# A change to a kernel

A Trainium2 kernel in raw Bass. Each change is traced through the code before it is run; then its result is given, and at the end why.

## The inputs

From the reference program:

~~~python
D_MODEL = 1024
BATCH = 1
SEQ = 256
DEPTH = 2
CTX_LEN = 256
GRID_W = 64
N_EVEN = (DEPTH + 1) // 2
N_ODD = DEPTH // 2
EPS = 1e-6
MLA_HEADS = 8
QK_NOPE = 64
QK_ROPE = 32
QK_HEAD = QK_NOPE + QK_ROPE
V_HEAD = 64
Q_LORA = 384
KV_LORA = 256
ROPE_BASE = 10000.0
Q_BLOCK = 128
FNET_GROUPS = 4
FNET_GROUP_W = 128
FNET_W = FNET_GROUPS * FNET_GROUP_W
CONF_GROUPS = 4
CONF_W = 512
CONF_WIDTH = 31
SC_W = 512
SC_WIDTH = 3
D_FF = -(-8 * D_MODEL // (3 * 256)) * 256
EVEN_KV_END = Q_LORA + KV_LORA + QK_ROPE
EVEN_IN = EVEN_KV_END + FNET_W
EVEN_MIX = MLA_HEADS * V_HEAD + FNET_W
ODD_IN = 2 * CONF_W + 3 * SC_W
ODD_MIX = CONF_W + SC_W
DEPTH_2 = 1
N_MIXERS = 2
N_MOD = 6
NORM_EPS = 1e-6
NA_HEADS = 16
NA_HEAD_DIM = D_MODEL // NA_HEADS
NA_WIN_H = 8
NA_WIN_W = 16
HY_FILTER_WIDTH = 64
HY_EMB_DIM = 33
HY_BANDS = (HY_EMB_DIM - 1) // 2
HY_SHORT_WIDTH = 3
HY_DECAY_TARGET = 1e-2
HY_SHORT_DECAY_PCT = 0.3
HY_LONG_DECAY_PCT = 1.5
D_FF_2 = 2816
FFN_CONV_WIDTH = 3
def setup_inputs(seed=0):
    out = dict(first_inputs(seed))
    for name, value in second_inputs(seed + 1).items():
        if name != "x":
            out[name + "_2"] = value
    return out
def setup_inputs(seed=0):
    import zlib
    import numpy as np
    out = dict(_drawn_inputs(seed))
    spreads = {}
    factors = {'ctx': 4.611,
     'a_q_ln_g': 8.0,
     'a_kv_ln_g': 8.0,
     'a_w_uq': 2.678,
     'a_w_uk': 2.957,
     'a_q_norm_g': 8.0,
     'a_k_norm_g': 8.0,
     'b_conf_dw_b': 8.0,
     'b_conf_ln_g': 7.388,
     'b_conf_ln_b': 8.0,
     'l0_norm1_2': 8.0,
     'l0_na_q_gain_2': 8.0,
     'l0_na_k_gain_2': 8.0,
     'l0_na_rpb_2': 8.0,
     'l0_ffn_conv_b_2': 31.669,
     'l0_norm2_2': 8.0}
    for name, (base, spread) in spreads.items():
        noise = np.random.default_rng([zlib.crc32(name.encode()), seed]).standard_normal(out[name].shape)
        drawn = base * np.exp(spread * noise) if base else spread * noise
        out[name] = jnp.asarray(drawn.astype(out[name].dtype))
    for name, factor in factors.items():
        out[name] = (out[name] * factor).astype(out[name].dtype)
    return out
~~~

## The kernel

This version passes the check below. Parts that the changes do not touch are left out, as marked.

~~~python
import math
from contextlib import ExitStack
import numpy as np
import concourse.bass as bass
from concourse import mybir
P = 128
D = 1024
KT = D // P
T = 256
F_FF = 2816
FT = F_FF // P
EPS = 1e-6
LAYERS = 3
MODS = 6 * KT
MLA_H, NOPE, ROPE_D, QK, VH = 8, 64, 32, 96, 64
QL_T, KVL_T, FN_T = 3, 2, 4
CONF_K, SC_K, CG = 31, 3, 4
NA_H, NA_D, GRID_W, WIN = 16, 64, 64, 16
ROWS = T // GRID_W
# ... lines 20 to 22 left out
BLK = KT * P
RING = 6
AGRP = 4
# ... lines 26 to 45 left out
N_A = LAYERS * MODS
# ... lines 47 to 84 left out
    out, at = {}, 0
    for name, n in sizes:
        out[name] = (at, at + n)
        at += n
    return out, at
PARAMS, N_PARAMS = columns([
    ("c", LAYERS * KT * 2), ("ada_b", LAYERS * MODS), ("norm1", LAYERS * KT), ("norm2", LAYERS * KT),
    ("q_ln", QL_T), ("kv_ln", KVL_T), ("q_norm", 1), ("k_norm", 1), ("k_nope", 1),
    ("conf_dw", CG * CONF_K), ("conf_b", CG), ("ln_g", CG), ("ln_b", CG), ("sc_dw", CG * SC_K),
    ("na_q", 1), ("na_k", 1), ("ff_conv", FT * 4)])
N_SELECT = 142
CONSTS, N_CONSTS = columns([
    ("ident", P), ("ones", 1), ("of_pair", 2), ("of_rope", MLA_H), ("of_query", 1), ("of_cond", 2), ("cos", T),
    ("sin", T), ("dft_c", 2 * P), ("dft_n", 2 * 2 * T), ("mask", GRID_W)])
# ... lines 99 to 106 stand in the diff
    t = np.zeros((P, N_CONSTS), np.float32)
    def put(name, a):
        c0, _ = CONSTS[name]
        t[:a.shape[0], c0:c0 + a.shape[1]] = a
    put("ident", np.eye(P))
    put("ones", np.ones((P, 1)))
    row = np.arange(P)[:, None]
    put("of_pair", (row // NA_D == np.arange(2)).astype(np.float32))
    put("of_rope", np.repeat((row >= NOPE) & (row < QK), MLA_H, axis=1).astype(np.float32))
    put("of_query", (row < QK).astype(np.float32))
    put("of_cond", (row % 32 == np.arange(2)).astype(np.float32))
    per_axis = ROPE_D // 4
    inv = np.float32(10000.0) ** (-np.arange(per_axis, dtype=np.float32) / np.float32(per_axis))
    n = np.arange(T)
# ... lines 121 to 131 left out
    norm = 1.0 / math.sqrt(T * P)
    both = np.stack([np.cos(w) * norm, -np.sin(w) * norm])
# ... lines 134 to 139 left out
def program(nc, weights, ada, xt_in, ctx1_in, ctx2_in, params_in, consts_in, rpb_in, out_t):
# ... lines 141 to 144 left out
    with ctx:
# ... lines 146 to 185 left out
        bank = [ctx.enter_context(nc.psum_tensor(f"bank{i}", [P, 2 * T], fp)) for i in range(8)]
# ... lines 187 to 240 left out
        cond_copied = sem("cond_row_copied")
# ... lines 242 to 267 left out
        def place_tile(name, b, taken, made=None):
            if made is None:
                made_count[b] += 1
                made = (full[b], made_count[b])
            tiles[name] = (b, made, last_taken[b])
            last_taken[b] = taken
        def used(w):
            return (w_used, w + 1)
        def place_stat(name, b):
            place_tile(("sum", name), b, (root_ready, STAT_ORDER.index(name) + 1))
        def place_norm(n):
            place_stat(("norm", n), 7)
            place_tile(("inv", n), 4 if n == 1 else 5, (tmp_ready, KT * (n + 1)))
        def place_rows(g):
# ... lines 282 to 295 stand in the diff
        place_tile(("inv", "ql"), 6, (ltmp_ready, QL_T))
        place_stat("kv", 7)
        place_tile(("inv", "kv"), 4, (ltmp_ready, QL_T + KVL_T))
        for g in range(FN_T):
            place_tile(("dft1", g), (2, 3, 0, 5)[g], (f1_ready, g + 1))
        for g in range(FN_T):
            place_tile(("dft2", g), 2 + g % 2, (o_lo, g + 1))
        for u in range(8):
            place_tile(("pj", u), u % 2, (unit_ready, u + 1), None if u < 7 else used(W_UK))
        place_stat("mq", 5)
        place_stat("mk", 7)
        for t in range(4):
            place_tile(("v0", t), t, (v_ready, t + 1), None if t < 3 else used(W_UV))
        for h in range(MLA_H):
            place_tile(("inv", "mk", h), 4 + h % 2, (head_ready, h + 1))
# ... lines 311 to 314 left out
        def place_attention(name, heads, at0, o0):
            for n in range(2 * heads):
                place_tile((name, "sc", n), (7, 0, 1, 6)[n % 4], (exp_ready, at0 + n + 1))
                place_tile((name, "tr", n), 2 + n % 2, turned_by(name, at0, n))
            for p in range(heads // 2):
                place_tile((name, "o", p), 4 + p % 2, (o_normed, at0 // 4 + p + 1))
        def place_ffn(layer):
            if layer == 0:
                place_stat(("norm", 5), 4)
# ... lines 324 to 326 left out
            for j in range(KT):
                place_tile(("out", layer, j), j % 4, (x_updated, 2 * KT * layer + j + 1),
# ... lines 329 to 331 left out
                place_rows((24, 27)[layer])
            if layer == 1:
                place_tile(("inv", 5), 6, (tmp_ready, KT * 6))
            for b in range(4):
                place_tile(("acc", layer, b), b, (x_updated, KT * (2 * layer + 1) + 2 * b + 2),
                           used((W_FF0, W_FF1, W_FF2)[layer] + 3 * FT - 1))
            for s in range(2):
                place_tile(("up", layer, s), 4 + s, (ff_mul, FT * (layer + 1) + s + 1), used(-1))
        place_attention("mla", MLA_H, 0, 4)
        place_ffn(0)
        place_norm(3)
        place_rows(25)
        for j in range(N_IN1):
            g = j // 2
# ... lines 346 to 352 stand in the diff
            place_tile(("inv", "conf", half), 5, (cn_ready, half + 1))
        place_ffn(1)
        place_norm(6)
        for j in range(16):
            place_tile(("qk", j), j % 3, (unit_ready, 8 + j + 1), used(W_K2 + j))
            place_stat(("qk", j), 3 + 4 * (j % 2))
            place_tile(("inv", "qk", j), 4 + j % 2, (head_ready, MLA_H + j + 1))
        for half in range(2):
            for t in range(4):
                place_tile(("v2", half, t), ((6, 1, 2, 0), (3, 4, 5, 2))[half][t], (v_ready, 4 + 4 * half + t + 1),
                           used(W_V2 + 4 * half + 3) if t == 3 else None)
        place_attention("na", NA_H, 16, 16)
        place_ffn(2)
        for s in range(2):
            place_tile(("gate", s), 6 + s, (ff_pad, FT), used(-1))
# ... lines 368 to 397 left out
        def _(sp):
            def load_w(w, s):
                if w - RING in WHOLE:
                    sp.wait_ge(w_used, w - RING + 1)
                elif w >= RING:
# ... lines 403 to 405 left out
            def ada_to(n):
                while ada_next[0] < n:
# ... lines 408 to 411 left out
                    else:
# ... lines 413 to 416 left out
                        elif old >= 0:
# ... lines 418 to 442 left out
        def _(pool):
# ... lines 444 to 451 left out
            def add_squares(n):
                v = sq_of(n)
                for k in range(1, POOLED[n]):
                    pool.wait_ge(*squared(n, k))
                    nc.gpsimd.tensor_tensor(v[:, 0, :], v[:, 0, :], v[:, k, :], ADD).then_inc(added, 1)
                    pooled[0] += 1
                    if k + 1 < POOLED[n]:
                        pool.wait_ge(added, pooled[0])
            def mask_bias(h):
                pool.wait_ge(b_loaded[h % BIAS_HOMES], 16 * (h // BIAS_HOMES + 1))
                nc.gpsimd.tensor_tensor(bias_of(h), bias_of(h), cc("mask").unsqueeze(2).broadcast_to([P, GRID_W, DRS]),
                                        ADD).then_inc(bias_ready, 1)
            pooled = [0]
            add_squares(0)
            add_squares(1)
            pool.wait_ge(rope_ready, 1)
# ... lines 468 to 475 stand in the diff
                    continue
                pool.wait_ge(taps_made, m + 1)
                if k > 1:
                    pool.wait_ge(pool_taps, added_to(m - 1))
                first = tap[:, (m - 1) % TAP_RING, :] if k == 1 else cacc[:, g, :]
                nc.gpsimd.tensor_tensor(cacc[:, g, :], first, tap[:, m % TAP_RING, :], ADD).then_inc(pool_taps, 1)
                if k == POOL_K - 1:
                    pool.wait_ge(pool_taps, added_to(m))
                    pool.wait_ge(base_ready, POOL_CONV.index(g) + 1)
                    nc.gpsimd.tensor_tensor(cacc[:, g, :], cacc[:, g, :], ccen[:, g, :], ADD).then_inc(pool_taps, 1)
            add_squares(4)
            add_squares(6)
            pool.wait_ge(s_tab, 16)
            pool.wait_ge(ada_summed, AGRP * sums_before(24))
# ... lines 490 to 502 left out
            add_squares(7)
        @block.scalar
        def _(act):
# ... lines 506 to 515 left out
                    if n not in WHOLE:
                        split_hi(n, n % RING, n // RING + 1)
                    hi_next[0] += 1
            def warm(func):
                act.wait_ge(const_ready, 2)
                nc.scalar.activation(warmed[:], eps[:], func).then_inc(act_seq, 1)
                steps[0] += 1
                act.wait_ge(act_seq, steps[0])
            def root(name, width, bias=eps):
                b = wait_tile(act, ("sum", name))
                c0, c1 = STATS[name]
                nc.scalar.activation(stat[:, c0:c1], b[:, 0:c1 - c0], ACT.Sqrt, bias=bias[:], scale=1.0 / width)\
                    .then_inc(root_ready, 1)
            def ada_copy(g):
                b = wait_tile(act, ("rows", g))
# ... lines 531 to 538 stand in the diff
                src, upd = NORMS[n][0], UPDATES[n]
                if k == 0 and n < 2:
                    act.wait_ge((s_x, s_ctx)[n], 16)
                if k == 0 and n == 5:
                    act.wait_ge(s_ctx, 32)
                if src == "x" and upd:
                    act.wait_ge(x_updated, KT * (upd - 1) + k + 1)
                v = ctxT if src == "c" else xT
                nc.scalar.activation(sq_of(n)[:, k, :], v[:, k, :], ACT.Square)\
                    .then_inc(ctx_sq if n == 5 else sq_ready, 1)
            def norm_root(n):
                act.wait_ge(const_ready, 2)
                root(("norm", n), D)
            def shift(n, k):
                _, c0, col, layer, which = NORMS[n]
                act.wait_ge(tmp_ready, KT * n + k + 1)
                sh = mods[:, layer, 3 * KT * which + k, col:col + 1]
                nc.scalar.activation(h_hi[:, k, c0:c0 + T], tmp[:, k, :], ACT.Identity, bias=sh).then_inc(hhi_ready, 1)
            def norm(n):
                for k in range(KT):
                    shift(n, k)
            def project_out(w0, n):
                for j in range(KT):
                    split_to(w0 + max(j + LEAD, 5))
                    if j:
                        square(n, j - 1)
                    if j in (1, 2, 3, 4) and n == 2:
                        square(5, 2 * j - 2)
# ... lines 567 to 575 stand in the diff
                act.wait_ge(nmax_ready, at0 + n + 1)
                if n >= PROBS:
                    act.wait_ge(full_of((name, "tr", n - PROBS)), tiles[name, "tr", n - PROBS][1][1])
                nc.scalar.activation(prob[:, n % PROBS, :], b[:, :], ACT.Exp, bias=nmax[:, n:n + 1],
                                     scale=query_scale(n), accum_out=rsum[:, n:n + 1]).then_inc(exp_ready, 1)
            def attention(name, heads, at0, o0, query_scale, w_next, begun=0):
                def turned(n):
                    if name == "na" and n % 4 == 3:
                        return
                    b = wait_tile(act, (name, "tr", n))
                    j, e = n // 2, n % 2
                    if j >= 2:
                        act.wait_ge(pv_done, at0 + 2 * (j - 1))
                    nc.scalar.copy(probT[:, j % 2, e, :, :], b[:, :].rearrange("p (k q) -> p k q", k=4))\
# ... lines 590 to 649 left out
                    high(0)
                    hi(7, splits_on)
                    activate(1)
                    if layer == 2:
                        gelu(1)
                    high(1)
                    hi(8, splits_on and more)
                    hi(9, splits_on and more)
                warm(ACT.Silu if layer < 2 else ACT.Gelu)
                for i in range(FT // 2 - (layer == 2)):
                    turn(i, more=layer or i < FT // 2 - 1)
                if layer == 2:
                    turn(FT // 2 - 1, splits_on=False)
                hi_next[0] = w0 + 3 * FT + (LEAD if layer else 2)
# ... lines 664 to 673 stand in the diff
            split_to(1)
            for k in range(4):
                shift(0, k)
            ada_copy(1)
            ada_copy(3)
# ... lines 679 to 684 stand in the diff
            def query_hi(k):
                act.wait_ge(ltmp_ready, k + 1)
                nc.scalar.copy(q_hi[k], tmp[:, 4 + k, :]).then_inc(lhi_ready, 1)
            for j in range(N_IN0):
                if j == 0:
                    for k in range(KT):
                        square(1, k)
                split_to(W_IN0 + j + LEAD)
                if j == 3:
                    norm_root(1)
                if j == 4:
                    act.wait_ge(lat_ready, QL_T)
                    latent_square(1024, work[:, 0:768])
                if j == 5:
                    root("ql", QL_T * P)
# ... lines 700 to 705 left out
                if j == 9:
                    root("kv", KVL_T * P)
# ... lines 708 to 733 left out
            root("mq", 1, eps_q)
            root("mk", QK)
# ... lines 736 to 739 left out
            mq0 = STATS["mq"][0]
# ... lines 741 to 748 left out
            norm_root(3)
            split_to(W_IN1 + 3)
            norm(3)
# ... lines 752 to 767 left out
            for j in range(N_IN1):
# ... lines 769 to 776 left out
                if j == 4:
                    cond_copy(1)
# ... lines 779 to 783 left out
                elif 8 <= j < 16 and j % 2 == 0:
# ... lines 785 to 796 left out
            root(("conf", 0), P)
            split_to(W_OUT1 + 5)
            centred_square(1)
            root(("conf", 1), P)
# ... lines 801 to 815 left out
            norm_root(6)
            norm(6)
# ... lines 818 to 838 left out
        def _(dve):
# ... lines 840 to 872 left out
            def sum_mod_blocks(n):
                for m in range(sums_next[0], sums_next[0] + n):
                    g, s = SUM_GROUPS[m // AGRP], m % AGRP
                    later = g >= N_A // AGRP // LAYERS * 2
                    if s == 0 and g in (SUM_GROUPS[0], 28):
                        dve.wait_ge(cond_copied, 2 * later + 2)
# ... lines 879 to 885 left out
            def invert(name):
                c0, c1 = STATS[name]
                dve.wait_ge(root_ready, STAT_ORDER.index(name) + 1)
                nc.vector.reciprocal(stat[:, c0:c1], stat[:, c0:c1]).then_inc(inv_ready, 1)
            def norm_gain(n):
                src, c0, col, layer, which = NORMS[n]
                m0 = 3 * KT * which
                if n == 1:
                    invert(("norm", 1))
                    dve.wait_ge(s_ctx, 16)
                if n == 5:
                    dve.wait_ge(s_ctx, 32)
                if n not in (0, 1, 5):
                    invert(("norm", n))
                if n == 5:
                    dve.wait_ge(mod_ready, len(ROW_GROUPS))
                else:
                    wait_mods(dve, MOD_GROUPS[n])
                step(nc.vector.scalar_tensor_tensor(
                    out=gain[:], in0=mods[:, layer, m0 + KT:m0 + 2 * KT, col], scalar=1.0,
                    in1=pc("norm2" if which else "norm1", KT * layer, KT), op0=ADD, op1=MUL))
# ... lines 907 to 918 left out
            def norm(n):
                norm_gain(n)
                norm_tiles(n, 0, KT)
            def norm_tiles(n, k0, k1):
                scale(n, k0)
                scale(n, k0 + 1)
                for k in range(k0, k1):
                    if k + 2 < k1:
                        scale(n, k + 2)
                    shift_low(n, k)
# ... lines 929 to 932 left out
            def maximum(name, n):
# ... lines 934 to 948 left out
                else:
                    step(nc.vector.tensor_reduce(nmax[:, n:n + 1], b[:, :], AX.X, ALU.max, negate=True))
                    c = STATS["mq"][0] + row_of(n)
# ... lines 952 to 989 left out
                    if name == "mla":
                        sum_mod_blocks(1)
                if name == "na":
                    turned(2 * heads - 1)
                out_lo(heads // 2 - 2)
                out_normed(heads // 2 - 1)
                out_lo(heads // 2 - 1)
            def project_out(layer, w0):
                wait_mods(dve, 12 * layer + 6)
                for j in range(KT):
                    split_to(w0 + max(j + LEAD, 5))
                    if layer == 1 and j == 6:
                        ada_take(26)
                    b = wait_tile(dve, ("out", layer, j))
# ... lines 1004 to 1011 stand in the diff
                def turn(i, splits_on=True, more=True):
                    def lo(j, on=True):
                        if on:
                            split_lo(3 * 2 * i + (w0 + j), (w0 + j) % RING, 3 * 2 * i + splits_to(w0 + j))
                    def convolve(s):
                        at = PARAMS["ff_conv"][0]
                        nc.vector.tensor_copy(taps[:, s, :], par[:, bass.ds(8 * i + (at + 4 * s), 4)])\
                            .then_inc(dve_seq, 1)
                        dve.wait_ge(dve_seq, 2 * i + (seq[0] + s + 1))
                        dve.wait_ge(ff_pad, 2 * i + (s + 1))
                        nc.vector.tensor_scalar(cv[:, s, 0, :], gpad[:, s, 0:T], taps[:, s, 0:1], None, MUL)\
                            .then_inc(ff_cv, 1)
                        for m in (1, 2):
                            dve.wait_ge(ff_cv, 6 * i + (3 * s + m))
# ... lines 1026 to 1043 left out
                    if layer == 1 and i == 3:
                        norm_gain(5)
# ... lines 1046 to 1100 left out
            invert(("norm", 0))
# ... lines 1102 to 1105 left out
            norm_tiles(0, 0, 4)
# ... lines 1107 to 1111 left out
            norm_tiles(0, 4, KT)
# ... lines 1113 to 1124 left out
            for j in range(N_IN0):
                split_to(W_IN0 + j + LEAD)
                if j == 3:
                    norm_gain(1)
                if j == 5:
                    invert("ql")
# ... lines 1131 to 1135 left out
                if j == 7:
                    dve.wait_ge(hlo_ready, 2 * KT)
                    inv = wait_tile(dve, ("inv", "ql"))
# ... lines 1139 to 1145 left out
                if j == 9:
                    invert("kv")
# ... lines 1148 to 1158 left out
            inv = wait_tile(dve, ("inv", "kv"))
# ... lines 1160 to 1185 left out
            for u in range(4, 8):
# ... lines 1187 to 1190 left out
                for e in range(2):
                    rows = slice(e * NOPE, (e + 1) * NOPE)
                    ins = nc.vector.tensor_scalar(keysT[0:NOPE, 2 * (u - 4) + e, :], b[rows, :], pc("k_nope")[rows, :],
                                                  None, MUL)
                ins.then_inc(unit_ready, 1)
            invert("mq")
            invert("mk")
            sum_mod_blocks(3)
            dve.wait_ge(unit_ready, 8)
            for h in range(MLA_H):
                inv = wait_tile(dve, ("inv", "mk", h))
                dve.wait_ge(rope_placed, h + 1)
                nc.vector.tensor_tensor(keysT[0:QK, h, :], keysT[0:QK, h, :], inv[0:QK, :], MUL).then_inc(head_ready, 1)
                if h in (4, 7):
                    maximum("mla", h // 2 - 2 + h % 2)
                    maximum("mla", h // 2 - 1 + h % 2)
# ... lines 1207 to 1213 stand in the diff
            norm_tiles(3, 0, KT)
            split_to(W_IN1 + 3)
            tap_list = [(g, k) for g in range(CG) if g not in POOL_CONV for k in range(CONF_K)]
            taps_done, tap_seq = [0], {}
            def conv_taps(n):
                for g, k in tap_list[taps_done[0]:taps_done[0] + n]:
                    src = confp[:, g, 1 + k:1 + k + T]
                    wk = pc("conf_dw", CONF_K * g + k)
                    acc = bank[7][:, (k % 2) * T:(k % 2 + 1) * T]
                    if k < 2:
                        if g == tap_list[-1][0]:
                            dve.wait_ge(conv_done, 1)
                        ins = nc.vector.tensor_scalar(acc, src, wk, pc("conf_b", g) if k == 0 else 0.0, MUL, ADD)
                    else:
# ... lines 1228 to 1279 left out
            def conf_normed(half):
                g = 2 * half
                inv = wait_tile(dve, ("inv", "conf", half))
# ... lines 1283 to 1290 left out
            for j in range(N_IN1):
# ... lines 1292 to 1300 left out
                elif 8 <= j < 16 and j % 2:
# ... lines 1302 to 1307 left out
                elif j >= 16:
# ... lines 1309 to 1329 left out
            invert(("conf", 0))
# ... lines 1331 to 1334 left out
            invert(("conf", 1))
# ... lines 1336 to 1343 left out
            norm(4)
            ffn(1)
            norm(6)
            for j in range(17):
# ... lines 1348 to 1357 left out
                if j:
# ... lines 1359 to 1361 left out
                    invert(("qk", i))
# ... lines 1363 to 1371 left out
            norm(7)
            ffn(2)
        @block.tensor
        def _(pe):
# ... lines 1376 to 1383 left out
            def ada_rows(g, ks=range(KT)):
                b = bank[tiles["rows", g][0]]
                home = a_raw if g in RAW_STREAM else vals
                if ks[0] == 0:
                    if row_place(g) < 2:
                        pe.wait_ge(ada_cleared, row_place(g) + 1)
                    write_tile(pe, ("rows", g))
                for k in ks:
                    s, part = k // 2, k % 4
                    if k % 2 == 0:
                        if g in RAW_STREAM:
                            pe.wait_ge(a_loaded[s], 16 * RAW_STREAM.index(g) + 16)
                        else:
                            pe.wait_ge(fourth_loaded[s], 16)
                    ins = nc.tensor.matmul(b[32 * part:32 * part + 2, :], cs[:, g // (MODS // AGRP), k, :],
                                           home[:, s, (k % 2) * 512:(k % 2 + 1) * 512], start=(k < 4), stop=(k >= 4),
                                           tile_position=(0, 32 * part))
                    if k % 2:
                        ins.then_inc(a_used, 1)
# ... lines 1403 to 1407 left out
                                           start=True, stop=True)
                ins.then_inc(ada_turned, 1)
            def sums(name, tiles_of, select):
                b = write_tile(pe, ("sum", name))
                n = select.shape[1]
                for t, parts in enumerate(tiles_of):
                    for k, part in enumerate(parts):
                        ins = nc.tensor.matmul(b[:, t * n:(t + 1) * n], part, select, start=(k == 0),
                                               stop=(k == len(parts) - 1))
                ins.then_inc(full_of(("sum", name)), 1)
            def spread(name, cols, m=P):
                b = write_tile(pe, name)
                for t, c in enumerate(cols):
                    ins = nc.tensor.matmul(b[0:m, t * P:(t + 1) * P], c, ident, start=True, stop=True)
# ... lines 1422 to 1429 stand in the diff
            def norm_sums(n, part=slice(None)):
                order = sum_order(n)
                b = bank[tiles["sum", ("norm", n)][0]]
                for k in order[part]:
                    if k == order[0]:
                        write_tile(pe, ("sum", ("norm", n)))
                    if k:
                        pe.wait_ge(*squared(n, k))
                    else:
                        pe.wait_ge(added, sum(POOLED[m] - 1 for m in SQ_ORDER[:SQ_ORDER.index(n) + 1]))
                    for t in range(2):
                        ins = nc.tensor.matmul(b[:, t:t + 1], sq_of(n)[:, k, t * P:(t + 1) * P], ones,
                                               start=(k == order[0] and t == 0), stop=(k == order[-1] and t == 1))
                    if k == order[-1]:
                        ins.then_inc(full_of(("sum", ("norm", n))), 1)
            def norm_spread(n):
                pe.wait_ge(inv_ready, STAT_ORDER.index(("norm", n)) + 1)
                c0 = STATS["norm", n][0]
                spread(("inv", n), [column(c0), column(c0 + 1)])
            def hold_clock(b, n):
                for _ in range(n):
                    nc.tensor.matmul(bank[b][:, :], ident, con[:, 0:2 * T], start=True, stop=True)
            def norm(n, rows=None):
# ... lines 1453 to 1469 stand in the diff
                b = write_tile(pe, name)
                split_ready(w)
                for k in range(KT):
                    if k in between:
                        between[k]()
                    if after_norm is not None:
                        pe.wait_ge(hlo_ready, KT * after_norm + k + 1)
                    a = wtile(w, k * P, P)
                    ins = split3(b[:, 0:n], a[0], a[1], rhs(h_hi, k), rhs(h_lo, k), k == 0, k == KT - 1)
                ins.then_inc(w_used, 1)
            def project_four(names, w, rhs, order, ready, between={}):
                banks = [write_tile(pe, name) for name in names]
                split_ready(w + len(names) - 1)
                for k in order:
# ... lines 1484 to 1486 left out
                    for j, b in enumerate(banks):
# ... lines 1488 to 1497 left out
            def scores(name, rows, j):
                for n in (2 * j, 2 * j + 1):
                    b = write_tile(pe, (name, "sc", n))
                    q, k = rows(2 * (j // 2) + n % 2)
# ... lines 1502 to 1504 left out
            def attention(name, heads, at0, rows, values, values_ready, begun):
# ... lines 1506 to 1533 left out
                for j in range(begun, 2):
                    scores(name, rows, j)
                for j in range(heads):
                    turn(2 * j)
                    turn(2 * j + 1)
                    if j + 2 < heads:
                        if name == "mla" and j == 0:
                            pe.wait_ge(head_ready, MLA_H)
                        scores(name, rows, j + 2)
                    if j:
                        weigh(j - 1)
                weigh(heads - 1)
            def project_out(layer, w0):
                def mixed_ready(k):
                    return (o_lo, 8 * layer + (1 + (k if layer == 2 else (k + 4) % KT)))
                order = list(range(KT)) if layer == 2 else [4, 5, 6, 7, 0, 1, 2, 3]
                def second_half_sums():
                    conf_squares(1)
                    ada_rows(26, range(4))
                    conf_spread(1)
                between = {5: lambda: conf_sum(1), 7: lambda: conf_spread(0), 0: second_half_sums,
                           2: lambda: ada_rows(26, range(4, KT))} if layer == 1 else {}
                project_four([("out", layer, j) for j in range(4)], w0, mixed, order, mixed_ready, between)
                for j in range(4, KT):
# ... lines 1558 to 1565 stand in the diff
                    def up(s):
                        b = tiles[("up", layer, s)][0]
                        pe.wait_ge(ff_mul, 2 * i + (g0 + s + 1))
                        write_tile(pe, ("up", layer, s))
                        if layer == 2:
                            write_tile(pe, ("gate", s))
                        ws = [w0 + 2 * s + e for e in range(2)]
                        outs = [bank[b][:, e * T:(e + 1) * T] if layer < 2 else bank[b][:, 0:T] if e
                                else bank[tiles["gate", s][0]][:, 0:T] for e in range(2)]
                        if isinstance(i, int) and i == 0 and s == 0:
                            pe.wait_ge(split_done, splits_to(ws[1]))
                            for k in range(KT):
                                pe.wait_ge(hlo_ready, KT * (2, 4, 7)[layer] + k + 1)
                                for e in range(2):
                                    a = wtile(ws[e], k * P, P)
# ... lines 1581 to 1616 left out
                    norm_spread(5)
                with pe.Fori(2, FT // 2 - 1) as i:
                    turn(i)
                turn(FT // 2 - 1)
            pe.wait_ge(cs_ready, 1)
            def first_products(ks):
                for k in ks:
                    pe.wait_ge(hlo_ready, k + 1)
                    for j in range(2):
                        if k == 0:
                            write_tile(pe, ("in0", j))
                            split_ready(W_IN0 + j)
                        a = wtile(W_IN0 + j, k * P, P)
                        ins = split3(bank[tiles["in0", j][0]][:, 0:T], a[0], a[1], xs(h_hi, k), xs(h_lo, k), k == 0,
# ... lines 1631 to 1639 stand in the diff
            ada_columns(2)
            norm_spread(0)
            ada_rows(1)
            first_products(range(0, 2))
            ada_rows(3, range(4))
            ada_columns(1)
# ... lines 1646 to 1652 stand in the diff
                sums("ql", [[lsq[:, 1024 + k * T + t * P:1024 + k * T + (t + 1) * P] for k in range(QL_T)]
                            for t in range(2)], ones)
            def key_sums():
                pe.wait_ge(lsq_ready, 1 + KVL_T)
                sums("kv", [[lsq[:, k * 512 + t * P:k * 512 + (t + 1) * P] for k in range(KVL_T)] for t in range(4)],
                     ones)
            for j in range(2, N_IN0):
                if j < 7:
                    project(("in0", j), W_IN0 + j, xs, T)
                else:
                    project(("in0", j), W_IN0 + j, both, 2 * T, 1 if j == 7 else None, {4: key_sums} if j == 9 else {})
                if j == 2:
                    norm_sums(1)
                if j == 3:
# ... lines 1667 to 1669 left out
                if j == 6:
                    pe.wait_ge(inv_ready, STAT_ORDER.index("ql") + 1)
                    c0 = STATS["ql"][0]
                    spread(("inv", "ql"), [column(c0 + t) for t in range(2)])
            pe.wait_ge(s_tab, 16)
            for g in range(FN_T):
# ... lines 1676 to 1680 left out
                if g == 1:
                    pe.wait_ge(inv_ready, STAT_ORDER.index("kv") + 1)
                    c0 = STATS["kv"][0]
                    spread(("inv", "kv"), [column(c0 + t) for t in range(4)])
# ... lines 1685 to 1717 left out
            def unit_sums(u):
                pe.wait_ge(usq_ready, u + 1)
                if u < 4:
                    b = write_tile(pe, ("sum", "mq")) if u == 0 else bank[tiles["sum", "mq"][0]]
# ... lines 1722 to 1726 left out
                    if u == 3:
                        ins.then_inc(full_of(("sum", "mq")), 1)
                        pe.wait_ge(full_of(("sum", "mq")), tiles["sum", "mq"][1][1])
                        pe.sem_inc(w_used, N_UQ)
                else:
                    b = bank[tiles["sum", "mk"][0]]
                    if u == 4:
                        write_tile(pe, ("sum", "mk"))
# ... lines 1735 to 1742 left out
                    if u == 7:
                        ins.then_inc(full_of(("sum", "mk")), 1)
# ... lines 1745 to 1764 left out
            pe.wait_ge(inv_ready, STAT_ORDER.index("mk") + 1)
            c0 = STATS["mk"][0]
            def latent_rows(h):
                return querT[0:QK, h, :], keysT[0:QK, h, :]
            for h in range(MLA_H):
                spread(("inv", "mk", h), [column(c0 + t * MLA_H + h, QK) for t in range(4)], QK)
# ... lines 1771 to 1775 left out
            norm(2, 24)
            ffn(0)
            norm(3, 25)
# ... lines 1779 to 1786 left out
            def conf_squares(half):
                pe.wait_ge(csq_ready, half + 1)
                sums(("conf", half), [[csq[:, g, t * P:(t + 1) * P]] for g in (2 * half, 2 * half + 1) for t in range(2)],
                     ones)
            def conf_spread(half):
                pe.wait_ge(inv_ready, STAT_ORDER.index(("conf", half)) + 1)
                c0 = STATS["conf", half][0]
                spread(("inv", "conf", half), [column(c0 + t) for t in range(4)])
# ... lines 1795 to 1803 left out
            for j in range(2, N_IN1):
# ... lines 1805 to 1808 left out
                if j == 4:
                    cond_spread(1)
# ... lines 1811 to 1815 left out
            norm(4, 27)
# ... lines 1817 to 1832 left out
            norm_sums(6)
# ... lines 1834 to 1837 left out
            def spread_qk(i):
                pe.wait_ge(inv_ready, STAT_ORDER.index(("qk", i)) + 1)
# ... lines 1840 to 1846 left out
            for j in range(17):
                if j < 3:
                    key_part(j, T, range(KT))
                elif j < 16:
# ... lines 1851 to 1857 left out
            def head_rows(h):
                rows = slice((h % 2) * NA_D, (h % 2 + 1) * NA_D)
                return querT[rows, h // 2, :], keysT[rows, h // 2, :]
            for half in range(2):
                banks = [bank[tiles["v2", half, t][0]] for t in range(4)]
                for q4 in range(4):
# ... lines 1864 to 1871 left out
                    for e in range(2):
                        k = 2 * q4 + e
                        a = wtile(w, e * 512, 512)
                        for t in range(4):
                            if k == 0:
                                write_tile(pe, ("v2", half, t))
                            ins = split3(banks[t][:, :], h_hi[:, k, t * P:(t + 1) * P], h_lo[:, k, t * P:(t + 1) * P],
# ... lines 1879 to 1884 left out
            norm(7)
            ffn(2)
def pack_weights(i):
# ... lines 1888 to 1899 left out
    q, kv, kr, fn = np.split(a, [QL_T * P, (QL_T + KVL_T) * P, (QL_T + KVL_T) * P + ROPE_D], axis=1)
    swapped = np.r_[QK - ROPE_D // 2:QK, NOPE:QK - ROPE_D // 2]
    across(W_IN0, np.concatenate([q, fn, kv, np.zeros((D, NOPE), np.float32), kr, kr[:, swapped - NOPE]], axis=1))
# ... lines 1903 to 1924 left out
def pack_ada(i):
    m = np.stack([i["ada_w"][0], i["ada_w"][1], i["l0_w_mod_2"]])
    m = m.reshape(LAYERS, AGRP, 2, P, MODS // AGRP, AGRP * P)
    rows = m.transpose(0, 4, 1, 3, 2, 5).reshape(N_A // AGRP, AGRP, P, BLK)
    sums = m.reshape(LAYERS, D, MODS // AGRP, AGRP, P).transpose(0, 2, 3, 4, 1).reshape(N_A // AGRP, AGRP, P, BLK)
    rows[SUM_GROUPS] = sums[SUM_GROUPS]
    return np.ascontiguousarray(rows.reshape(N_A, P, BLK))
# ... lines 1932 to 1963 left out
def pack_rpb(rpb):
    rows = rpb[:, WIN // 2 - ROWS:WIN // 2 - 1 + ROWS, :]
    side = (TOEP - rpb.shape[2]) // 2
    t = np.pad(rows[:, ::-1], ((0, 0), (0, 0), (side, side))).transpose(0, 2, 1)
# ... lines 1968 to 1983 left out
~~~

## The check

Each version is built for the chip and then run in the instruction-level simulator with its race detector on. The run must end, and the outputs must be finite and agree with the reference within bounds. A version can fail by a data race, a semaphore race, a deadlock, NaN or inf, wrong values, a read of memory that it has not written, or a refusal by the build. The simulator fills memory that was never written with NaN and refuses most reads of bytes that still belong to an earlier tile.

## Change 1, to the kernel above

~~~diff
--- before.py
+++ after.py
@@ -99,8 +99,8 @@
 STATS, N_STAT = columns(
     [(("norm", n), 2) for n in range(8)] + [("kv", 4), ("ql", 2), ("mq", 2 * MLA_H), ("mk", 4 * MLA_H), (("conf", 0), CG), (("conf", 1), CG)]
     + [(("qk", j), 8 if j < 8 else 4) for j in range(16)])
-SQ_ORDER = (0, 1, 5, 2, 3, 4, 6, 7)
-STAT_ORDER = ([("norm", 0), ("norm", 1), "ql", "kv", "mq", "mk", ("norm", 5), ("norm", 2), ("norm", 3), ("conf", 0),
+SQ_ORDER = (0, 1, 2, 5, 3, 4, 6, 7)
+STAT_ORDER = ([("norm", 0), ("norm", 1), "ql", "kv", "mq", "mk", ("norm", 2), ("norm", 5), ("norm", 3), ("conf", 0),
                ("conf", 1),
                ("norm", 4), ("norm", 6)] + [("qk", j) for j in range(16)] + [("norm", 7)])
 def constant_table():
@@ -282,14 +282,14 @@
             n = row_place(g)
             place_tile(("rows", g), 2 if n in (1, 3) else 6, (ada_copied, n + 1), (a_used, AGRP * (n + 1)))
             place_tile(("columns", g), (3, 4)[n % 2] if n < 4 else 6, (mod_ready, n + 1), (ada_turned, n + 1))
-        def place_cond(n, b0):
+        def place_cond(n, banks):
             for half in range(2):
-                place_tile(("cond", n, half), b0 + half, (cond_copied, 2 * n + half + 1))
+                place_tile(("cond", n, half), banks[half], (cond_copied, 2 * n + half + 1))
         for g in ROW_GROUPS[:4]:
             place_rows(g)
         place_norm(0)
         place_norm(1)
-        place_cond(0, 0)
+        place_cond(0, (0, 2))
         for j in range(N_IN0):
             place_tile(("in0", j), j % 4, (kr_taken, 1) if j == 9 else (lat_ready, j + 1), used(W_IN0 + j))
         place_stat("ql", 5)
@@ -346,7 +346,7 @@
             taken = ((sc_out, j - 15) if j >= 16 else (conf_ready, g + 1) if j % 2
                      else (sg_ready, g + 1) if j < 8 else (scc_ready, g - 3))
             place_tile(("in1", j), j % 4, taken, used(W_IN1 + j))
-        place_cond(1, 4)
+        place_cond(1, (4, 5))
         for half in range(2):
             place_tile(("csum", half), 4, (cen_ready, half + 1))
             place_stat(("conf", half), 5)
@@ -468,8 +468,8 @@
             pool.wait_ge(o_lo, FN_T)
             for h in range(MLA_H):
                 nc.gpsimd.tensor_copy(keysT[NOPE:QK, h, :], rope_k[NOPE:QK, :]).then_inc(rope_placed, 1)
+            add_squares(2)
             add_squares(5)
-            add_squares(2)
             add_squares(3)
             for m, (g, k) in enumerate(POOL_TAPS):
                 if k == 0:
@@ -531,8 +531,8 @@
                 if row_place(g):
                     act.wait_ge(ada_turned, row_place(g))
                 nc.scalar.copy(ada_s[:], b[:, :]).then_inc(ada_copied, 1)
-            def cond_copy(n):
-                for half in range(2):
+            def cond_copy(n, halves=range(2)):
+                for half in halves:
                     b = wait_tile(act, ("cond", n, half))
                     nc.scalar.copy(cond_row[n][:, half * 512:(half + 1) * 512], b[:, :]).then_inc(cond_copied, 1)
             def square(n, k):
@@ -567,9 +567,9 @@
                         square(5, 2 * j - 1)
                 warm(ACT.Sqrt)
                 square(n, KT - 1)
+                norm_root(n)
                 if n == 2:
                     norm_root(5)
-                norm_root(n)
                 norm(n)
             def exponential(name, at0, query_scale, n):
                 b = wait_tile(act, (name, "sc", n))
@@ -664,10 +664,10 @@
             act.wait_ge(s_par, 16)
             nc.scalar.activation(cs[:].rearrange("p l k c -> p (l k c)"), pc("c", 0, LAYERS * KT * 2), ACT.Silu)\
                 .then_inc(cs_ready, 1)
-            cond_copy(0)
             ada_copy(0)
             for k in range(KT):
                 square(0, k)
+            cond_copy(0, range(1))
             warm(ACT.Sqrt)
             ada_copy(2)
             norm_root(0)
@@ -679,6 +679,7 @@
             split_to(3)
             for k in range(4, KT):
                 shift(0, k)
+            cond_copy(0, range(1, 2))
             lsq = sq[:, :, :].rearrange("p k t -> p (k t)")
             def latent_square(c0, src):
                 nc.scalar.activation(lsq[:, c0:c0 + src.shape[1]], src, ACT.Square).then_inc(lsq_ready, 1)
@@ -1004,8 +1005,6 @@
                     nc.vector.scalar_tensor_tensor(out=xT[:, j, :], in0=b[:, 0:T],
                                                    scalar=mods[:, layer, 2 * KT + j, 0:1], in1=xT[:, j, :],
                                                    op0=MUL, op1=ADD).then_inc(x_updated, 1)
-                if layer == 0:
-                    invert(("norm", 5))
             def ffn(layer):
                 w0, g0 = (W_FF0, W_FF1, W_FF2)[layer], FT * layer
                 split_to(w0 + LEAD - 1)
@@ -1207,7 +1206,9 @@
             attention("mla", MLA_H, 0, 4, W_OUT0)
             add_mod_biases(sums_before(10))
             project_out(0, W_OUT0)
-            norm(2)
+            norm_gain(2)
+            invert(("norm", 5))
+            norm_tiles(2, 0, KT)
             ffn(0)
             norm_gain(3)
             split_to(W_IN1 + 2)
@@ -1422,8 +1423,8 @@
                 ins.then_inc(full_of(name), 1)
             def column(c, m=P):
                 return stat[:, c:c + 1].broadcast_to([P, m])
-            def cond_spread(n):
-                for half in range(2):
+            def cond_spread(n, halves=range(2)):
+                for half in halves:
                     spread(("cond", n, half), [cs[:, 2 * n, 4 * half + k, 0:1].broadcast_to([P, P]) for k in range(4)])
             def sum_order(n):
                 return [0, *range(POOLED[n], KT)] if n in (2, 4, 7) else [*range(POOLED[n], KT), 0]
@@ -1453,17 +1454,19 @@
                 early, late = ((slice(0, -1), slice(-1, None)) if n in (2, 4, 7) else (slice(0, 0), slice(0, None)))
                 norm_sums(n, early)
                 if rows:
-                    ada_rows(rows, range(2) if n in (2, 4) else range(4))
+                    ada_rows(rows, range(2))
                 else:
                     hold_clock(6, 3)
                 norm_sums(n, late)
-                if rows:
-                    ada_rows(rows, range(2, 4) if n in (2, 4) else range(4, 6))
+                if n == 2:
+                    norm_sums(5)
+                elif rows:
+                    ada_rows(rows, range(2, 4))
                 else:
                     hold_clock(6, 2)
                 norm_spread(n)
                 if rows:
-                    ada_rows(rows, range(4, KT) if n in (2, 4) else range(6, KT))
+                    ada_rows(rows, range(2 if n == 2 else 4, KT))
                 else:
                     hold_clock(6, 6)
             def project(name, w, rhs, n, after_norm=None, between={}):
@@ -1558,8 +1561,6 @@
                     if layer == 1 and j == 6:
                         ada_columns(26)
                     project(("out", layer, j), w0 + j, mixed, T)
-                if layer == 0:
-                    norm_sums(5)
             def ffn(layer):
                 w0, g0 = (W_FF0, W_FF1, W_FF2)[layer], FT * layer
                 def turn(i):
@@ -1631,9 +1632,9 @@
                                      k == KT - 1)
                         if k == KT - 1:
                             ins.then_inc(w_used, 1)
+            ada_rows(0)
             pe.wait_ge(s_con, 16)
-            cond_spread(0)
-            ada_rows(0)
+            cond_spread(0, range(1))
             ada_columns(0)
             ada_rows(2)
             norm_sums(0)
@@ -1646,7 +1647,9 @@
             ada_rows(3, range(4, KT))
             first_products(range(2, 3))
             ada_columns(3)
-            first_products(range(3, KT))
+            first_products(range(3, 4))
+            cond_spread(0, range(1, 2))
+            first_products(range(4, KT))
             lsq = sq[:, :, :].rearrange("p k t -> p (k t)")
             def query_sums():
                 pe.wait_ge(lsq_ready, 1)
~~~

### Trace

**Step 1. The hunks in order.**
- `SQ_ORDER`, `STAT_ORDER`: norms 2 and 5 swap. This touches the counts on `added`, `root_ready` and `inv_ready`.
- `place_cond(0, (0, 2))`: cond half 1 moves from bank 1 to bank 2. `place_cond(1, (4, 5))` keeps its banks.
- Pool: `add_squares(2)` now precedes `add_squares(5)`.
- `cond_copy` and `cond_spread` take `halves`.
- ACT `project_out`: `norm_root(n)` precedes `norm_root(5)`.
- ACT start: `ada_copy(0)`, squares, cond half 0; half 1 follows `shift(0, 4..7)`.
- DVE: `invert(("norm", 5))` moves from `project_out` to between `norm_gain(2)` and `norm_tiles(2, 0, KT)`.
- PE `norm`: new splits of `ada_rows`, with `norm_sums(5)` inside `norm(2)`. It leaves `project_out`.
- PE start: `ada_rows(0)` before `s_con`, half 0 next, half 1 after `first_products(range(3, 4))`.

**Step 2. Stat order.** `place_stat` and `invert` use `STAT_ORDER.index(name) + 1`. The new list gives norm 2 the value 7 and norm 5 the value 8.
- ACT issues `norm_root(2)` and then `norm_root(5)`, so `root_ready` goes 7, 8.
- On DVE, `norm_gain(2)` reaches `invert(("norm", n))` because 2 is not in `(0, 1, 5)`, and `invert(("norm", 5))` follows. `inv_ready` goes 7, 8.
- `norm_spread(2)` waits for 7. `norm_spread(5)`, in layer 1, waits for 8.

Could a second invert of norm 5 survive? The one in `project_out` is deleted, and `norm_gain(5)` skips it. The numbering agrees.

**Step 3. Square sums.** `norm_sums` waits on `added` for the sum of `POOLED[m] - 1` up to n's place. For norm 2 that now counts 0, 1, 2; for norm 5 it counts 0, 1, 2, 5. Pool runs `add_squares(0)`, `(1)`, then `(2)`, `(5)`, `(3)`, the same order, and it alone increments `added`. PE sums 2 before 5.

Can Pool stall on norm 2 while norm 5 is needed? Pool waits on `squared(2, k)`, which ACT produces in `project_out` up to `square(n, KT - 1)`, before either root, and otherwise on its own count `added`. ACT's squares of 5 come at j = 1..4. No return path to PE blocks them. The body of `squared` is left out. The index it uses cannot be read; the ACT order of squares is unchanged.

**Step 4. Cycle test around norm(2).**
- PE: `norm_sums(2)` early, `ada_rows(24, range(2))`, late sums, `norm_sums(5)`, `norm_spread(2)`.
- ACT: root 2, root 5, then `norm(2)`, whose shifts wait on `tmp_ready`.
- DVE: invert 2, gain, invert 5 (needs root 5), then the tiles.

PE reaches the sums of 5 before it waits for inversion 7. ACT needs only the two full sums for its roots. DVE then gets both. The chain runs one way.

**Step 5. Bank 4 and the squares of norm 5.** The sum of norm 5 is still placed in bank 4 by `place_stat(("norm", 5), 4)`. Its predecessor there is the attention output p = 2. Its successor is `("up", 0, 0)` in bank 4, whose `write_tile` waits for `root_ready` 8 through `last_taken`. The norm sum of 2 is in bank 7, its inverse in bank 5 and rows 24 in bank 6, so the interleaved accumulation groups share no bank.

PE now reads `sq_of(5)` later. Could `tmp` or `h_hi` overwrite those bytes if they are shared? `norm_tiles(2)` follows invert 5, and the ACT shifts follow `norm_root(5)`. Both are behind the full sum of 5, which carries the last read.

**Step 6. Row pieces.** Norm 2 takes k = 0,1, then 2..7. Norm 3 takes 0,1, then 2,3, then 4..7. Norm 4 is unchanged. Each piece starts at an even k, so `if k % 2 == 0` still waits for each slot's load, and every odd k still gives one `a_used`: four per group. `start=(k < 4)` depends on k alone. Norm 7 has no rows and keeps `hold_clock`.

**Step 7. Cond half 0.** PE waits `cs_ready` before anything here. `ada_rows(0)` uses `cs` and the weight home, not `con`, and waits for its loads. The constants are first used in `spread`, after `s_con`. ACT copies rows 0, squares eight tiles, then copies half 0, so `cond_copied` is 1. `ada_copy(2)` waits `ada_turned` 1, which PE produces after half 0. In bank 0, `in0` 0 waits `cond_copied` 1, already issued ahead of all shifts.

**Step 8. Cond half 1 in bank 2.** Placement order in bank 2 is rows g2, rows g3, cond half 1, `in0` 2. PE order is `ada_rows(2)`, `ada_rows(3)`, half 1 after k = 3, then `project(("in0", 2))`. The same order.
- The half-1 write waits `ada_copied` 4, produced by `ada_copy(3)`, which ACT runs before `shift(0, 4)`.
- Rows carry `a_used` as their made count, so half 1 takes `full[2]` value 1.
- `in0` 2 waits `cond_copied` 2.
- Bank 1 now starts with `in0` 1, with no earlier tile.

Each later count is computed by `place_tile`, so losing one full in bank 1 shifts nothing by hand.

**Step 9. Does half 1 close a cycle?** ACT reaches it after shifts 4..7, which need DVE's `norm_tiles(0, 4, KT)`. Those depend on modulations from columns 1 and 3, which PE issues before half 1. PE's half 1 needs `hlo_ready` 4, given by `norm_tiles(0, 0, 4)`. The remaining question is a DVE wait on `cond_copied` 2 before the second `norm_tiles`. The printed wait is in `sum_mod_blocks`; its first call is in left-out lines. The visible calls follow much later, so the printed order shows no cycle.

**Step 10. Readers of `cond_row[0]`.** DVE waits `2 * later + 2`, so 2 for layer 0, which needs both halves; the second set gives 3 and 4 and the wait is 4. ACT alone increments. A partial row cannot be read through this wait.

**Step 11. Weighing.** All renumbered counts match their issue order, and the moved bank is guarded on both sides. The riskiest new access is half 1's write to bank 2, closed by the `last_taken` of rows g3 and by `in0` 2 waiting `cond_copied` 2. A deadlock through an unprinted early `sum_mod_blocks` is the main remaining risk. The forecast is a pass.

Verdict before the run: it passes the check (chance of passing: 83 in 100).

### Result

The version passed the check.

## Why change 1 passed

A near version deadlocked:

~~~text
DeadlockException: Deadlock detected!
simulate(): machine quiescent with 9 timeline(s) still parked — deadlock:
  Core 0: PE waits for ACT, ACT waits for PE.
  The program has branches, so an instruction said to be still to come may never run.
  Core 0: PE is stuck at I-5718 (EventSemaphore, just before kernel.py:1377): cond_row_copied (Sem147) is 0 and must be >= 1. ACT I-1273 (TensorCopy, kernel.py:537) would add 1, but comes 8 instructions after I-1258, where ACT is stuck; 3 more instructions would add to it.
[cut]
~~~

From that version to this one:

~~~diff
--- before.py
+++ after.py
@@ -283,12 +283,12 @@
             place_tile(("rows", g), 2 if n in (1, 3) else 6, (ada_copied, n + 1), (a_used, AGRP * (n + 1)))
             place_tile(("columns", g), (3, 4)[n % 2] if n < 4 else 6, (mod_ready, n + 1), (ada_turned, n + 1))
-        def place_cond(n, b0):
+        def place_cond(n, banks):
             for half in range(2):
-                place_tile(("cond", n, half), b0 + half, (cond_copied, 2 * n + half + 1))
+                place_tile(("cond", n, half), banks[half], (cond_copied, 2 * n + half + 1))
         for g in ROW_GROUPS[:4]:
             place_rows(g)
         place_norm(0)
         place_norm(1)
-        place_cond(0, 0)
+        place_cond(0, (0, 2))
         for j in range(N_IN0):
             place_tile(("in0", j), j % 4, (kr_taken, 1) if j == 9 else (lat_ready, j + 1), used(W_IN0 + j))
@@ -347,5 +347,5 @@
                      else (sg_ready, g + 1) if j < 8 else (scc_ready, g - 3))
             place_tile(("in1", j), j % 4, taken, used(W_IN1 + j))
-        place_cond(1, 4)
+        place_cond(1, (4, 5))
         for half in range(2):
             place_tile(("csum", half), 4, (cen_ready, half + 1))
@@ -532,6 +532,6 @@
                     act.wait_ge(ada_turned, row_place(g))
                 nc.scalar.copy(ada_s[:], b[:, :]).then_inc(ada_copied, 1)
-            def cond_copy(n):
-                for half in range(2):
+            def cond_copy(n, halves=range(2)):
+                for half in halves:
                     b = wait_tile(act, ("cond", n, half))
                     nc.scalar.copy(cond_row[n][:, half * 512:(half + 1) * 512], b[:, :]).then_inc(cond_copied, 1)
@@ -668,4 +668,5 @@
             for k in range(KT):
                 square(0, k)
+            cond_copy(0, range(1))
             warm(ACT.Sqrt)
             ada_copy(2)
@@ -679,5 +680,5 @@
             for k in range(4, KT):
                 shift(0, k)
-            cond_copy(0)
+            cond_copy(0, range(1, 2))
             lsq = sq[:, :, :].rearrange("p k t -> p (k t)")
             def latent_square(c0, src):
~~~

The easiest place to break was bank 0 at the start. Cond half 0 is placed there just before `("in0", 0)`, so the first `write_tile` of `first_products(range(0, 2))` waits for `cond_copied` 1. PE issues `ada_rows(3, range(4))` and `ada_columns(1)` only after those products, and ACT needs rows 3 in `ada_copy(3)`. `cond_copy(0, range(1))`, ahead of `ada_copy(2)` and all shifts, keeps the chain one-way.

The near version copied both halves after `shift(0, 4..7)`. Its message fits: PE needs `cond_row_copied` at 1, and I-1273, which would add it, is 8 instructions behind the ACT instruction that is stuck. That stuck instruction is likely `ada_copy(3)`, whose rows or preceding turn PE issues later; the message does not name it.

The move to bank 2 avoids a second cycle (not run alone). With half 1 in bank 1, `("in0", 1)` would need `cond_copied` 2 at k = 0, while PE issues half 1 only after k = 3. In bank 2 the next tile is `("in0", 2)`, written after half 1, and the half-1 copy follows `ada_copy(3)`.

The rule comes from the code: engines run in program order, and each `write_tile` waits for the bank's previous taker.

On a chip. No chip run of this version is shown, and a pass in the simulator leaves that open.

The trace in hindsight. Step 7 decided the case: half 0's copy is "already issued ahead of all shifts", which is what the near version lacked. Step 8 covers the other half: rows 3 in bank 2 give `ada_copied` 4, and `("in0", 2)` waits for `cond_copied` 2, which recounts correctly. Step 11 named half 1 as the riskiest access, while the near run stuck on half 0; both were traced.

Step 9 left a doubt over an unprinted early `sum_mod_blocks`; the run ended, so no such deadlock arose. Step 3 rested on the unprinted body of `squared`, and step 5 on partly unprinted placements around bank 4; the pass supports both.

To carry over. When a PSUM tile's fill or copy is moved or split, list for its bank the next writer's wait, and check that the engine making that increment does not first need something the waiting engine issues later.
